# A change to a kernel

A Trainium2 kernel in Tile for eight cores. Each change is traced through the code before it is run; then its result is given, and at the end why.

## The inputs

From the reference program:

~~~python
D_MODEL = 1024
BATCH = 1
SEQ = 1024
DEPTH = 2
N_A_LAYERS = DEPTH // 2
N_B_LAYERS = DEPTH - N_A_LAYERS
GLA_HEADS = 4
GLA_DK = D_MODEL // 2
GLA_DV = D_MODEL
GLA_HK = GLA_DK // GLA_HEADS
GLA_HV = GLA_DV // GLA_HEADS
GLA_GATE_RANK = 16
GLA_GATE_NORM = 16.0
GLA_CHUNK = 64
DIFF_HEADS = 8
DIFF_HD = D_MODEL // (2 * DIFF_HEADS)
DIFF_VD = 2 * DIFF_HD
DIFF_QK = DIFF_HEADS * 2 * DIFF_HD
DIFF_V = DIFF_HEADS * DIFF_VD
Q_BLOCK = 128
ROPE_THETA = 10000.0
D_FF = 2816
CONV_WIDTH = 3
EPS = 1e-6
kernel_name = 'yoco_gla_diffattn_convffn'
_drawn_inputs = setup_float32
def setup_float32(seed: int = 0) -> dict:
    key = jax.random.key(0)
    ks = jax.random.split(key, 24)
    def nrm(k, shape, scale):
        return jax.random.normal(k, shape, jnp.float32) * scale
    def gain(k, shape):
        return 1.0 + 0.02 * jax.random.normal(k, shape, jnp.float32)
    D = D_MODEL
    return {
        'x': nrm(ks[0], (BATCH, SEQ, D), 1.0),
        'attn_norm_w': gain(ks[1], (DEPTH, D)),
        'ffn_norm_w': gain(ks[2], (DEPTH, D)),
        'gla_w_qkvg': nrm(ks[3], (N_A_LAYERS, D, 2 * GLA_DK + 2 * GLA_DV), D ** -0.5),
        'gla_w_gk1': nrm(ks[4], (N_A_LAYERS, D, GLA_GATE_RANK), D ** -0.5),
        'gla_w_gk2': nrm(ks[5], (N_A_LAYERS, GLA_GATE_RANK, GLA_DK), GLA_GATE_RANK ** -0.5),
        'gla_b_gk': nrm(ks[6], (N_A_LAYERS, GLA_DK), 0.1),
        'gla_onorm_w': gain(ks[7], (N_A_LAYERS, GLA_HV)),
        'gla_w_o': nrm(ks[8], (N_A_LAYERS, GLA_DV, D), GLA_DV ** -0.5),
        'kv_norm_w': gain(ks[9], (D,)),
        'w_kv': nrm(ks[10], (D, DIFF_QK + DIFF_V), D ** -0.5),
        'diff_w_q': nrm(ks[11], (N_B_LAYERS, D, DIFF_QK), D ** -0.5),
        'diff_lambda': nrm(ks[12], (N_B_LAYERS, 4, DIFF_HD), 0.1),
        'diff_subln_w': gain(ks[13], (N_B_LAYERS, DIFF_VD)),
        'diff_w_o': nrm(ks[14], (N_B_LAYERS, DIFF_V, D), DIFF_V ** -0.5),
        'ffn_w_in': nrm(ks[15], (DEPTH, D, 2 * D_FF), D ** -0.5),
        'ffn_conv_w': nrm(ks[16], (DEPTH, CONV_WIDTH, 2 * D_FF), CONV_WIDTH ** -0.5),
        'ffn_conv_b': nrm(ks[17], (DEPTH, 2 * D_FF), 0.02),
        'ffn_w_out': nrm(ks[18], (DEPTH, D_FF, D), D_FF ** -0.5),
        'final_norm_w': gain(ks[19], (D,)),
    }
def setup_float32(seed=0):
    import zlib
    import numpy as np
    out = dict(_drawn_inputs(seed))
    spreads = {}
    factors = {'ffn_norm_w': 2.716,
     'gla_onorm_w': 3.798,
     'kv_norm_w': 3.954,
     'diff_subln_w': 5.78,
     'final_norm_w': 2.83}
    for name, (base, spread) in spreads.items():
        noise = np.random.default_rng([zlib.crc32(name.encode()), seed]).standard_normal(out[name].shape)
        drawn = base * np.exp(spread * noise) if base else spread * noise
        out[name] = __import__('jax').numpy.asarray(drawn.astype(out[name].dtype))
    for name, factor in factors.items():
        out[name] = (out[name] * factor).astype(out[name].dtype)
    return out
def setup_inputs():
    return {k: jnp.asarray(v).astype(jnp.bfloat16) for k, v in setup_float32(0).items()}
~~~

## The kernel

This version passes the check below.

~~~python
import math
from contextlib import ExitStack
import ml_dtypes
import numpy as np
import concourse.bass as bass
from concourse import mybir
BF = mybir.dt.bfloat16
F32 = mybir.dt.float32
FR = mybir.dt.float32r
HF = mybir.dt.float16
ACTF = mybir.ActivationFunctionType
ALU = mybir.AluOpType
AX = mybir.AxisListType
G8 = [list(range(8))]
S = 1024
FF = 2816
FC = 352
TM = (128, 128, 96)
EPS = 1e-6
LAM_INIT = 0.8 - 0.6 * math.exp(-0.3 * 1)
NEG = -1e30
PIECES = ((0, 1), (1, 2), (2, 4), (4, 8))
def input_shard_spec():
    return {
        "x": (None, ("core_a", "core_b", "hbm"), None),
        "gla_w_gk2": (None, None, ("core_a", "core_b")),
        "gla_b_gk": (None, ("core_a", "core_b")),
        "gla_onorm_w": (None, "hbm"),
        "diff_w_q": (None, None, ("core_a", "core_b", "hbm")),
    }
def _consts():
    bf = ml_dtypes.bfloat16
    ident = np.eye(128, dtype=np.float32)
    negones = -np.ones((128, 128), np.float32)
    q = np.arange(128)
    mask_qk = np.where(q[None, :] > q[:, None], NEG, 0.0)
    mask_kq = mask_qk.T.copy()
    perm = np.zeros((128, 128), np.float32)
    for m in range(128):
        if m % 64 < 32:
            perm[m + 32, m] = -1.0
        else:
            perm[m - 32, m] = 1.0
    gmask = (q[:, None] <= q[None, :]).astype(np.float32)
    cm = np.concatenate([ident, negones, mask_qk, mask_kq, perm, gmask], axis=1).astype(bf)
    pos = np.arange(S, dtype=np.float32)
    inv = (10000.0 ** (-np.arange(0, 64, 2, dtype=np.float32) / 64)).astype(np.float32)
    f = pos[:, None] * inv[None, :]
    emb = np.concatenate([f, f, f, f], axis=-1)
    rope = np.concatenate([np.cos(emb).T, np.sin(emb).T], axis=1).astype(np.float32)
    return np.ascontiguousarray(cm), np.ascontiguousarray(rope)
def kernel(tc, ins, outs):
    nc = tc.nc
    with nc.allow_low_precision(reason="bf16 activations"), ExitStack() as es:
        with tc.manual_schedule(engines={mybir.EngineType.PE}):
            _body(tc, nc, ins, outs[0], es)
def _body(tc, nc, ins, out, es):
    pid = nc.sync.partition_id()
    cm_np, rope_np = _consts()
    cm_d = nc.inline_tensor(cm_np, name="cm_const")
    rope_d = nc.inline_tensor(rope_np, name="rope_const")
    V, A, P, T = nc.vector, nc.scalar, nc.gpsimd, nc.tensor
    A.preload_act_table_set("softplus")
    wp = es.enter_context(tc.tile_pool(name="wp", bufs=1))
    act = es.enter_context(tc.tile_pool(name="act", bufs=1))
    def after(dma, ins_):
        tc.add_manual_dep(dma.ins, ins_.ins.name,
                          mybir.DependencyInfo(mybir.DependencyClass.Sync, mybir.DependencyReason.DATA),
                          reason="pace load")
    def kview(ap):
        return ap.rearrange("(k p) n -> p k n", p=128)
    x_own = wp.tile([128, 1024], BF, name="x_own")
    nc.sync.dma_start(out=x_own[:], in_=ins["x"][0])
    cm = wp.tile([128, cm_np.shape[1]], BF, name="cm")
    nattn = wp.tile([128, 1024], BF, name="nattn")
    A.dma_start(out=nattn[:], in_=ins["attn_norm_w"][0:1, :].to_broadcast([128, 1024]))
    A.dma_start(out=cm[:, 0:128], in_=cm_d[:, 0:128])
    ident = cm[:, 0:128]
    negones = cm[:, 128:256]
    mask_qk = cm[:, 256:384]
    mask_kq = cm[:, 384:512]
    perm = cm[:, 512:640]
    gmask = cm[:, 640:768]
    wq_d = kview(ins["gla_w_qkvg"][0])
    hoff = (pid >> 1) * 128
    wvg = wp.tile([128, 8, 144], BF, name="wvg")
    wraw = wp.tile([128, 3, 8, 128], BF, name="wraw", tag="wqkv")
    nc.sync.dma_start(out=wvg[:, :, 128:144], in_=kview(ins["gla_w_gk1"][0]))
    nc.sync.dma_start(out=wvg[:, :, 0:128], in_=wq_d[:, :, bass.ds(pid * 128 + 1024, 128)])
    rows = wp.tile([19, 128], BF, name="rows")
    wgk2 = wp.tile([16, 128], BF, name="wgk2")
    nc.sync.dma_start(out=rows[8:9, :], in_=ins["gla_b_gk"][:, :])
    nc.sync.dma_start(out=rows[9:10, :], in_=ins["gla_onorm_w"][:, :])
    nc.sync.dma_start(out=rows[10:11, :], in_=ins["diff_subln_w"][:, :])
    nc.sync.dma_start(out=rows[0:8, :], in_=ins["attn_norm_w"][1:2, :].rearrange("l (k p) -> (l k) p", p=128))
    nc.sync.dma_start(out=rows[11:19, :], in_=ins["kv_norm_w"][:].rearrange("(k p) -> k p", p=128))
    nc.sync.dma_start(out=wgk2[:], in_=ins["gla_w_gk2"][0])
    def load_wo(src, dep=None):
        t = wp.tile([128, 8, 1024], BF, name="wo", tag="wo", bufs=1)
        v = kview(src)
        for j in range(4):
            d = nc.sync.dma_start(out=t[:, 2 * j:2 * j + 2], in_=v[:, 2 * j:2 * j + 2])
            if dep is not None:
                after(d, dep)
        return t
    def load_win(l, dep=None):
        t = wp.tile([128, 8, 2 * FC], BF, name="win", tag="win", bufs=1)
        v = kview(ins["ffn_w_in"][l])
        for j in range(2):
            for half in (1, 0):
                d = nc.sync.dma_start(out=t[:, 4 * j:4 * j + 4, half * FC:(half + 1) * FC],
                                      in_=v[:, 4 * j:4 * j + 4, bass.ds(pid * FC + half * FF, FC)])
                if dep is not None:
                    after(d, dep)
        return t
    def load_wout(l, deps=(None, None, None)):
        t = wp.tile([128, 3, 8, 1024], BF, name="wout", tag="wout", bufs=1)
        v = ins["ffn_w_out"][l].rearrange("(r q) n -> q r n", q=FC)
        def piece(j, dep=None):
            m = TM[j]
            for r in range(4):
                d = nc.sync.dma_start(out=t[0:m, j, 2 * r:2 * r + 2], in_=v[j * 128:j * 128 + m, 2 * r:2 * r + 2])
                if dep is not None:
                    after(d, dep)
        return t, piece
    crow = wp.tile([8, 2, FC], BF, name="crow")
    nrows = wp.tile([128, 2, 1024], BF, name="nrows")
    def gla_loads(dep):
        after(nc.sync.dma_start(out=wraw[:, 1], in_=wq_d[:, :, bass.ds(hoff + 512, 128)]), dep)
        after(nc.sync.dma_start(out=wraw[:, 0], in_=wq_d[:, :, bass.ds(hoff, 128)]), dep)
        after(nc.sync.dma_start(out=wraw[:, 2], in_=wq_d[:, :, bass.ds(pid * 128 + 2048, 128)]), dep)
        after(nc.sync.dma_start(out=cm[:, 128:], in_=cm_d[:, 128:]), dep)
        wo = load_wo(ins["gla_w_o"][0], dep)
        for half in range(2):
            c0 = pid * FC + half * FF
            after(nc.sync.dma_start(out=crow[0:6, half, :],
                                    in_=ins["ffn_conv_w"][:, :, bass.ds(c0, FC)].rearrange("l j c -> (l j) c")), dep)
            after(nc.sync.dma_start(out=crow[6:8, half, :], in_=ins["ffn_conv_b"][:, bass.ds(c0, FC)]), dep)
        after(nc.sync.dma_start(out=nrows[:], in_=ins["ffn_norm_w"][:, :].unsqueeze(0).to_broadcast([128, 2, 1024])), dep)
        return wo, load_win(0, dep)
    wz = wp.tile([128, 512], BF, name="wz")
    V.memset(wz[:], 0.0)
    def warm(ps_ap, n, rhs=None):
        for _ in range(n):
            T.matmul(ps_ap, wz[:, 0:128], wz[:] if rhs is None else rhs, start=True, stop=True)
    def small(name, w=1, dt=F32):
        return act.tile([128, w], dt, name=name, tag="small%d" % w, bufs=8 if w < 16 else 1)
    def f4(name, shape=(128, 1024), dt=F32):
        return act.tile(list(shape), dt, name=name, tag="f4", bufs=7)
    def b2(name, shape=(128, 1024)):
        return act.tile(list(shape), BF, name=name, tag="b2", bufs=7)
    mhalf = wp.tile([128, 8], F32, name="mhalf")
    P.memset(mhalf[:], -0.5)
    epsc = wp.tile([128, 8], F32, name="epsc")
    P.memset(epsc[:], EPS)
    ones_col = wp.tile([128, 1], BF, name="ones_col")
    V.memset(ones_col[:], 1.0)
    mark = {}
    def halves(h):
        return [x[:] for x in h] if isinstance(h, list) else [h[:, 0:512], h[:, 512:1024]]
    def rstd_halves(h, dummy=None, mid=(2, 4), then=None):
        ss = small("ss", 2)
        for half in range(2):
            junk = b2("junk")
            A.activation(junk[:, 0:512], halves(h)[half], ACTF.Square, scale=1.0 / 32,
                         accum_out=ss[:, half:half + 1])
            if dummy is not None:
                warm(dummy, mid[half], junk[:, 0:512])
        if then is not None:
            then()
        r = small("r")
        V.tensor_scalar(r[:], ss[:, 0:1], EPS, ss[:, 1:2], ALU.add, ALU.add)
        P.tensor_tensor(r[:], r[:], mhalf[:, 0:1], ALU.pow)
        return r
    def norm_allgather(h, w, dummy, pX, tail=5, pre=3, mid=(2, 4), pieces=PIECES):
        hw = f4("hw", dt=FR)
        rd = act.tile([128, 128], FR, name="rd", bufs=1)
        mine = act.tile([128, 8, 128], HF, name="mine", tag="b2", bufs=7)
        every = act.tile([128, 8, 8, 128], HF, name="every", tag="big", bufs=2)
        def weighted(half):
            hs = slice(half * 512, half * 512 + 512)
            if w is None:
                V.tensor_copy(hw[:, hs], halves(h)[half])
            else:
                V.tensor_mul(hw[:, hs], halves(h)[half], w[:, hs])
        if pre:
            warm(dummy, pre)
        with tc.manual_schedule(engines={mybir.EngineType.DVE}):
            weighted(0)
            r = rstd_halves(h, dummy, mid, lambda: weighted(1))
            V.tensor_scalar(rd[:], ident, r[:], None, ALU.mult)
        with tc.collective(replica_groups=G8, shared_outs=[every[:]], sems=len(pieces)) as cc:
            tps = []
            for n, (a, b) in enumerate(pieces):
                again = n == 2 and pieces is PIECES
                tp = tps[0] if again else pX("tp", (128, 4, 128))
                tps.append(tp)
                o = 2 if again else 0
                for k in range(a, b):
                    T.matmul(tp[:, k - a + o, :], hw[:, k * 128:(k + 1) * 128], rd[:], start=True, stop=True)
                js = slice(a, b)
                mark["mine"] = (V.tensor_copy if n % 2 == 0 else A.copy)(mine[:, js], tp[:, o:o + b - a, :])
                inc = cc.remote_dma_broadcast_einops(every[:, :, js, :], mine[:, js, :], remote_sem=cc.sems[n],
                                                     repeat="R p k t -> S p R k t")
                cc.wait_inc(cc.sems[n], inc, acquire=[every[:, :, js, :]])
        if tail:
            warm(dummy, tail)
        return every
    def mm_group(tiles, every, halves_last=False):
        first = None
        for j, (a, b) in enumerate(PIECES):
            pairs = [(x, half) for x in tiles for half in range(2)]
            if j == len(PIECES) - 1 and halves_last:
                pairs = [(x, half) for half in range(2) for x in tiles]
            for (psum, w, m), half in pairs:
                for k in range(a, b):
                    i = T.matmul(psum[0:m, half * 512:(half + 1) * 512], w[:, k, :],
                                 every[:, half * 4:(half + 1) * 4, k, :], start=(k == 0), stop=(k == 7))
                    if j == len(PIECES) - 1 and first is None:
                        first = i
        return first
    ps_es = ExitStack()
    ps = ps_es.enter_context(tc.tile_pool(name="ps0", bufs=1, space=bass.MemoryType.PSUM))
    def pA(name, shape=(128, 512), dt=F32):
        return ps.tile(list(shape), dt, name=name, tag="A", bufs=8)
    pB = pA
    vec = wp.tile([128, 19], F32, name="vec")
    cvec = wp.tile([128, 2, 3, 8], F32, name="cvec")
    nbgk = wp.tile([128, 1], F32, name="nbgk")
    def hsl(half):
        return slice(half * 512, half * 512 + 512)
    vt = act.tile([128, 8, 144], BF, name="vt")
    rmask = f4("rmask")
    dec = act.tile([128, 16], F32, name="dec")
    dk = act.tile([128, 8, 2], F32, name="dk")
    stb = act.tile([128, 8, 128], BF, name="stb")
    pay = act.tile([128, 8, 65], F32, name="pay", tag="hT0", bufs=1)
    payb = pay[:].bitcast(BF)
    bd = b2("bd", (128, 8, 128))
    with tc.manual_schedule(engines={mybir.EngineType.DVE, mybir.EngineType.Activation, mybir.EngineType.Pool}):
        kp = [pA("kp") for _ in range(2)]
        qp = [pA("qp") for _ in range(2)]
        warm(kp[0][:], 8)
        P.memset(rmask[:], 1.0)
        P.memset(rmask[:].rearrange("p (n c) -> p n c", c=64)[:, :, 0:1], 0.0)
        pieces0 = ((0, 2), (2, 4), (4, 6), (6, 8))
        every = norm_allgather(x_own, nattn, kp[0][:], pA, tail=0, pre=0, mid=(2, 2), pieces=pieces0)
        wo0, win0 = gla_loads(mark["mine"])
        vpb = pA("vpb", (128, 19), BF)
        T.transpose(vpb[:], rows[:], ident[0:19, 0:19])
        V.tensor_copy(vec[:], vpb[:])
        V.tensor_scalar(nbgk[:], vec[:, 8:9], -1.0, None, ALU.mult)
        warm(kp[0][:], 6)
        t1 = b2("t1")
        k_in = b2("k_in")
        k_end = b2("k_end")
        q_in = b2("q_in")
        q_in2 = b2("q_in2")
        sp = f4("sp")
        bcum = f4("bcum")
        eb = f4("eb")
        enb = f4("enb")
        st = act.tile([128, 8, 128], F32, name="st", tag="big", bufs=2)
        vps = [pA("vps", (128, 3, 144)) for _ in range(3)]
        def v_mm(i, a, b):
            for k in range(a, b):
                m = T.matmul(vps[i // 3][:, i % 3, :], every[:, i, k, :], wvg[:, k, :],
                             start=(k == 0 and i % 3 == 0), stop=(k == 7 and (i % 3 == 2 or i == 7)),
                             skip_group_check=True)
            return m
        def proj(psum, c, half, a, b):
            for k in range(a, b):
                T.matmul(psum[half][:], wraw[:, c, k, :], every[:, half * 4:(half + 1) * 4, k, :],
                         start=(k == 0), stop=(k == 7))
        def vcopy(eng, g, lo, hi):
            n = 3 if g < 2 else 2
            (eng.copy if eng is A else eng.tensor_copy)(vt[:, 3 * g:3 * g + n, lo:hi], vps[g][:, 0:n, lo:hi])
        def gate_t1(g):
            t1p = pB("t1p", (128, 512), BF)
            for i in range(4):
                T.transpose(t1p[0:16, i * 128:(i + 1) * 128], vt[:, 4 * g + i, 128:144], ident)
            V.tensor_copy(t1[0:16, hsl(g)], t1p[0:16, :])
        def gate_z(g):
            z = pB("z", (128, 512))
            T.matmul(z[:], wgk2[:], t1[0:16, hsl(g)], start=True, stop=True)
            A.activation(sp[:, hsl(g)], z[:], ACTF.Softplus, scale=-1.0, bias=nbgk[:])
        def scan(g):
            V.tensor_tensor_scan(bcum[:, hsl(g)], rmask[:, hsl(g)], sp[:, hsl(g)], 0.0, ALU.mult, ALU.add)
        for a, b in pieces0[:-1]:
            for i in range(8):
                v_mm(i, a, b)
        a, b = pieces0[-1]
        for i in range(8):
            v_mm(i, a, b)
            if i in (2, 5, 7):
                vcopy(V, i // 3, 128, 144)
                vcopy(A, i // 3, 0, 128)
        proj(kp, 1, 0, 0, 2)
        gate_t1(0)
        gate_t1(1)
        proj(kp, 1, 0, 2, 5)
        gate_z(0)
        gate_z(1)
        scan(0)
        scan(1)
        proj(kp, 1, 0, 5, 8)
        proj(kp, 1, 1, 0, 8)
        proj(qp, 0, 0, 0, 8)
        proj(qp, 0, 1, 0, 8)
        bl = bcum[:].rearrange("p (n c) -> p n c", c=64)[:, :, 63]
        A.activation(dec[:], bl, ACTF.Exp, scale=-1.0 / 16)
        A.activation(dk[:, :, 1], dec[:].rearrange("p (i o) -> p i o", o=2)[:, :, 1], ACTF.Copy)
        d2 = dec[:].rearrange("p (i o) -> p i o", o=2)
        V.tensor_mul(dk[:, :, 0], d2[:, :, 0], d2[:, :, 1])
        for half in range(2):
            A.activation(enb[:, hsl(half)], bcum[:, hsl(half)], ACTF.Exp, scale=1.0 / 16)
            A.activation(eb[:, hsl(half)], bcum[:, hsl(half)], ACTF.Exp, scale=-1.0 / 16)
        def kend(half, eng):
            hs = hsl(half)
            eng.tensor_mul(k_end[:, hs].rearrange("p (n c) -> p n c", c=64),
                         k_in[:, hs].rearrange("p (n c) -> p n c", c=64),
                         dk[:, 4 * half:4 * half + 4, :].rearrange("p i o -> p (i o)").unsqueeze(2).to_broadcast([128, 8, 64]))
        def qpart(half, part=None):
            hs = hsl(half)
            def v4(ap):
                return ap[:, hs].rearrange("p (i o c) -> p i o c", o=2, c=64)
            for o in range(2):
                if part not in (None, o):
                    continue
                V.scalar_tensor_tensor(v4(q_in2 if o == 0 else q_in)[:, :, o, :],
                                       qp[half][:].rearrange("p (i o c) -> p i o c", o=2, c=64)[:, :, o, :], 128.0 ** -0.5,
                                       v4(eb)[:, :, o, :], ALU.mult, ALU.mult)
            if part in (None, 2):
                P.tensor_mul(v4(q_in2)[:, :, 1, :], v4(q_in)[:, :, 1, :],
                         dec[:, 8 * half:8 * half + 8].rearrange("p (i o) -> p i o", o=2)[:, :, 0:1]
                         .to_broadcast([128, 4, 64]))
        def ke_xpose(half):
            tp = pB("ketp", (128, 4, 128), BF)
            for j in range(4):
                i = 4 * half + j
                T.transpose(tp[:, j, :], k_end[:, i * 128:(i + 1) * 128], ident)
            A.copy(keT[:, 4 * half:4 * half + 4], tp[:])
        def scores(half):
            sps = pB("sps", (128, 4, 128))
            for j in range(4):
                t0 = (4 * half + j) * 128
                T.matmul(sps[0:64, j, :], k_in[:, t0:t0 + 64], q_in2[:, t0:t0 + 128], start=True, stop=True)
                T.matmul(sps[64:128, j, 0:64], k_in[:, t0 + 64:t0 + 128], q_in2[:, t0:t0 + 64], start=True, stop=True)
                T.matmul(sps[64:128, j, 64:128], k_in[:, t0 + 64:t0 + 128], q_in[:, t0 + 64:t0 + 128], start=True, stop=True)
            return sps
        def mask(half, sps):
            bs = slice(4 * half, 4 * half + 4)
            V.tensor_mul(bd[:, bs, :], sps[:], gmask.unsqueeze(1).to_broadcast([128, 4, 128]))
        def contrib(half):
            cps = pB("cps", (128, 4, 128))
            for j in range(4):
                i = 4 * half + j
                if i < 7:
                    T.matmul(cps[:, j, :], keT[:, i, :], vt[:, i, 0:128], start=True, stop=True)
            return cps
        def state(half, j, cps):
            i = 4 * half + j
            if i == 0:
                V.tensor_copy(st[:, 1, :], cps[:, 0, :])
            else:
                V.scalar_tensor_tensor(st[:, i + 1, :], st[:, i, :], dk[:, i, 0:1], cps[:, j, :], ALU.mult, ALU.add)
            A.copy(stb[:, i + 1, :], st[:, i + 1, :])
        def gates_out(half):
            A.activation(gr[:, hsl(half)], gp[half][:], ACTF.Silu)
        def out_half(half, dummy):
            op = pA("op")
            for j in range(4):
                i = 4 * half + j
                T.matmul(op[:, j * 128:(j + 1) * 128], vt[:, i, 0:128], bd[:, i, :], start=True, stop=(i == 0))
                if i > 0:
                    T.matmul(op[:, j * 128:(j + 1) * 128], stb[:, i, :], q_in2[:, i * 128:(i + 1) * 128],
                             start=False, stop=True)
            hs = hsl(half)
            A.activation(sq[:, hs], op[:], ACTF.Square)
            V.scalar_tensor_tensor(payb[:, 4 * half:4 * half + 4, 0:128], op[:].rearrange("p (s t) -> p s t", t=128),
                                   vec[:, 9:10], gr[:, hs].rearrange("p (s t) -> p s t", t=128), ALU.mult, ALU.mult)
            return dummy
        def out_ss(half, dummy):
            ssp = pB("ssp", (128, 4))
            warm(dummy[:], 2)
            for j in range(4):
                i = 4 * half + j
                T.matmul(ssp[:, j:j + 1], sq[:, i * 128:(i + 1) * 128], ones_col[:], start=True, stop=True)
            V.tensor_copy(pay[:, 4 * half:4 * half + 4, 64:65], ssp[:].unsqueeze(2))
        for half in range(2):
            V.tensor_mul(k_in[:, hsl(half)], kp[half][:], enb[:, hsl(half)])
            kend(half, V if half == 0 else P)
        gr = f4("gr")
        sq = b2("sq")
        keT = b2("keT", (128, 8, 128))
        gp = [pA("gp"), pA("gp")]
        def g_mm(half, ks):
            for k in ks:
                T.matmul(gp[half][:], wraw[:, 2, k, :], every[:, half * 4:(half + 1) * 4, k, :],
                         start=(k == 0), stop=(k == 7))
        g_mm(0, range(8))
        ke_xpose(0)
        g_mm(1, range(0, 4))
        c0 = contrib(0)
        qpart(0)
        ke_xpose(1)
        s0 = scores(0)
        g_mm(1, range(4, 8))
        gates_out(0)
        state(0, 0, c0)
        qpart(1, 0)
        state(0, 1, c0)
        qpart(1, 1)
        state(0, 2, c0)
        qpart(1, 2)
        state(0, 3, c0)
        c1 = contrib(1)
        s1 = scores(1)
        state(1, 0, c1)
        mask(0, s0)
        state(1, 1, c1)
        mask(1, s1)
        state(1, 2, c1)
        gates_out(1)
        wps0 = pA("wps")
        out_half(0, wps0)
        warm(wps0[:], 2)
        out_half(1, wps0)
        out_ss(0, wps0)
        out_ss(1, wps0)
        warm(wps0[:], 7)
    wout0, wout0_piece = load_wout(0)
    ps_es.close()
    ps_es = ExitStack()
    ps = ps_es.enter_context(tc.tile_pool(name="ps0b", bufs=1, space=bass.MemoryType.PSUM, reuse_waits="tile"))
    def pA(name, shape=(128, 512), dt=F32):
        return ps.tile(list(shape), dt, name=name, tag="A", bufs=8)
    ys = [pA("y") for _ in range(6)]
    h1p = [pA("h1p") for _ in range(2)]
    warm(ys[0][:], 4)
    rx = act.tile([128, 8, 65], F32, name="rx", tag="hx0", bufs=1)
    with tc.collective(replica_groups=G8, shared_outs=[rx[:]], sems=1) as cc:
        inc = cc.remote_dma_broadcast_einops(rx[:], pay[:], remote_sem=cc.sems[0], rearrange="R p S f -> S p R f")
        cc.wait_inc(cc.sems[0], inc, acquire=[rx[:]])
    cvp = h1p[0][:].bitcast(BF)[:, 0:48].rearrange("p (a b c) -> p a b c", a=2, b=3)
    for half in range(2):
        for t in range(3):
            T.transpose(cvp[0:TM[t], half, t, :], crow[:, half, t * 128:t * 128 + TM[t]], ident[0:8, 0:8])
    V.tensor_copy(cvec[:, :, 0:2], cvp[:, :, 0:2])
    V.tensor_copy(cvec[0:96, :, 2], cvp[0:96, :, 2])
    rxb = rx[:].bitcast(BF)
    s4 = small("s4", 4)
    dgs = f4("dgs", (128, 4, 128), FR)
    ysb = act.tile([128, 4, 1024], FR, name="ysb", tag="big", bufs=2)
    ssr = rx[:, :, 64].rearrange("p (h o) -> p h o", o=2)
    with tc.manual_schedule(engines={mybir.EngineType.DVE, mybir.EngineType.Activation}):
        V.tensor_add(s4[:], ssr[:, :, 0], ssr[:, :, 1])
        V.tensor_scalar(s4[:], s4[:], 1.0 / 256, EPS, ALU.mult, ALU.add)
        P.tensor_tensor(s4[:], s4[:], mhalf[:, 0:4], ALU.pow)
        for h in range(4):
            for half in range(2):
                n = 2 * h + half
                if n >= 6:
                    ys.append(pA("y"))
                hs = slice(half * 512, half * 512 + 512)
                for kk in range(2):
                    i = T.matmul(ys[n][:], rxb[:, 2 * h + kk, 0:128], wo0[:, 2 * h + kk, hs], start=(kk == 0),
                                 stop=(kk == 1))
                    if n == 0 and kk == 0:
                        wout0_piece(0, i)
                (V.tensor_copy if half else A.copy)(ysb[:, h, hs], ys[n][:])
            if h == 1:
                V.tensor_mul(dgs[:], ident.unsqueeze(1).to_broadcast([128, 4, 128]),
                             s4[:].unsqueeze(2).to_broadcast([128, 4, 128]))
        for half in range(2):
            hs = slice(half * 512, half * 512 + 512)
            T.matmul(h1p[half][:], ident, x_own[:, hs], start=True, stop=False)
        for h in range(4):
            for half in range(2):
                hs = slice(half * 512, half * 512 + 512)
                T.matmul(h1p[half][:], dgs[:, h, :], ysb[:, h, hs], start=False, stop=(h == 3))
    ps_es.close()
    ps_es = ExitStack()
    ps = ps_es.enter_context(tc.tile_pool(name="ps0c", bufs=1, space=bass.MemoryType.PSUM, reuse_waits="tile"))
    def pA(name, shape=(128, 1024), dt=F32):
        return ps.tile(list(shape), dt, name=name, tag="A", bufs=4)
    def ffn(l, h, win, load_out, mid=None):
        first = pA("up")
        every = norm_allgather(h, nrows[:, l], first[:, 0:512], pA)
        if isinstance(h, list):
            hp = h
            h = act.tile([128, 1024], F32, name="h1", tag="h", bufs=2)
            for half in range(2):
                A.copy(h[:, half * 512:half * 512 + 512], hp[half][:])
        hT = [act.tile([128, 8, 128], BF, name="hT%d" % t, tag="hT%d" % t, bufs=1) for t in range(3)]
        P.memset(hT[2][TM[2]:128], 0.0)
        hx = [act.tile([128, 8, 128], BF, name="hx%d" % t, tag="hx%d" % t, bufs=1) for t in range(3)]
        ups = {}
        def up(half, t):
            ups[half, t] = first if (half, t) == (1, 0) else pA("up")
            c0 = half * FC + t * 128
            return ups[half, t], win[:, :, c0:c0 + TM[t]], TM[t]
        def cv(half, kind, t):
            return cvec[0:TM[t], half, t, (6 + l if kind == 3 else 3 * l + kind):(6 + l if kind == 3 else 3 * l + kind) + 1]
        gs = {}
        def conv(half, t, n=1):
            u = ups[half, t]
            m = TM[t]
            c = f4("c")
            if half == 1:
                gs[t] = f4("g")
            w = 1024 // n
            for b in range(n):
                lo, hi = b * w, (b + 1) * w
                A.activation(c[0:m, lo:hi], u[0:m, lo:hi], ACTF.Identity, bias=cv(half, 3, t), scale=cv(half, 2, t))
                for d in (1, 2):
                    l0 = max(lo, d)
                    V.scalar_tensor_tensor(c[0:m, l0:hi], u[0:m, l0 - d:hi - d], cv(half, 2 - d, t), c[0:m, l0:hi],
                                           ALU.mult, ALU.add)
                if half == 1:
                    A.activation(gs[t][0:m, lo:hi], c[0:m, lo:hi], ACTF.Silu)
                else:
                    V.tensor_mul(hT[t][0:m].rearrange("p a b -> p (a b)")[:, lo:hi], c[0:m, lo:hi], gs[t][0:m, lo:hi])
        def send(t):
            with tc.collective(replica_groups=G8, shared_outs=[hx[t][:]], sems=1) as cc:
                inc = cc.remote_dma_broadcast_einops(hx[t][:], hT[t][:], remote_sem=cc.sems[0],
                                                     rearrange="R p S f -> S p R f")
                cc.wait_inc(cc.sems[0], inc, acquire=[hx[t][:]])
        got = mm_group([up(1, 0), up(0, 0), up(1, 1)], every)
        wout = load_out(got)
        conv(1, 0)
        conv(0, 0)
        send(0)
        conv(1, 1)
        mm_group([up(0, 1)], every)
        conv(0, 1)
        send(1)
        mm_group([up(1, 2)], every)
        conv(1, 2)
        mm_group([up(0, 2)], every)
        conv(0, 2, n=2)
        send(2)
        yp = [pA("yp", (128, 512)) for _ in range(2)]
        warm(yp[0][:], 3)
        h2 = act.tile([128, 1024], F32, name="h2", tag="h", bufs=2)
        def out_mm(t, r, half):
            hs = slice(half * 512, half * 512 + 512)
            return T.matmul(yp[half][:], hx[t][0:TM[t], r, :], wout[0:TM[t], t, r, hs], start=(t == 0 and r == 0),
                     stop=(t == 2 and r == 7))
        for t in range(2):
            for r in range(8):
                for half in range(2):
                    out_mm(t, r, half)
        for half in range(2):
            hs = slice(half * 512, half * 512 + 512)
            for r in range(8):
                i = out_mm(2, r, half)
                if mid is not None and r == 0 and half == 0:
                    mid(i)
            V.tensor_add(h2[:, hs], yp[half][:], h[:, hs])
        return h2
    wkvq = wp.tile([128, 3, 8, 128], BF, name="wkvq", tag="wqkv")
    rope = []
    lamp = wp.tile([128, 4, 64], BF, name="lamp")
    def ffn0_loads(dep):
        wout0_piece(1, dep)
        wout0_piece(2, dep)
        wkv_d = kview(ins["w_kv"])
        after(nc.sync.dma_start(out=wkvq[:, 0], in_=wkv_d[:, :, bass.ds(pid * 128, 128)]), dep)
        after(nc.sync.dma_start(out=wkvq[:, 1], in_=wkv_d[:, :, bass.ds(pid * 128 + 1024, 128)]), dep)
        after(nc.sync.dma_start(out=wkvq[:, 2], in_=kview(ins["diff_w_q"][0])), dep)
        after(nc.sync.dma_start(out=lamp[:], in_=ins["diff_lambda"][0].unsqueeze(0).to_broadcast([128, 4, 64])), dep)
        return wout0
    def rope_loads(dep):
        for a in range(2):
            rope.append(f4("rope"))
            after(nc.sync.dma_start(out=rope[a][:], in_=rope_d[:, a * 1024:(a + 1) * 1024]), dep)
    h2 = ffn(0, h1p, win0, ffn0_loads, rope_loads)
    for k in range(8):
        P.tensor_scalar(wkvq[:, 0, k], wkvq[:, 0, k], vec[:, 11 + k:12 + k], 1.0, ALU.mult, ALU.mult)
        P.tensor_scalar(wkvq[:, 1, k], wkvq[:, 1, k], vec[:, 11 + k:12 + k], 1.0, ALU.mult, ALU.mult)
        P.tensor_scalar(wkvq[:, 2, k], wkvq[:, 2, k], vec[:, k:k + 1], 1.0, ALU.mult, ALU.mult)
    ps_es.close()
    ps_es = ExitStack()
    ps = ps_es.enter_context(tc.tile_pool(name="psq", bufs=1, space=bass.MemoryType.PSUM, reuse_waits="tile"))
    def pB(name, shape=(128, 512), dt=F32):
        return ps.tile(list(shape), dt, name=name, tag="B", bufs=4)
    first_b = pB("first_b")
    warm(first_b[:], 1)
    kps = [ps.tile([128, 512], F32, name="kps", tag="A", bufs=4) for _ in range(2)]
    qps = [ps.tile([128, 512], F32, name="qps", tag="A", bufs=4) for _ in range(2)]
    every = norm_allgather(h2, None, kps[0][:], pB)
    got = None
    raws, t1s = {}, {}
    def raw(p, scale, half):
        raws[half, scale] = b2("raw")
        A.activation(raws[half, scale][:, 0:512], p[half][:], ACTF.Copy, scale=scale)
    def qk_mm(p, c, half, a, b):
        for k in range(a, b):
            i = T.matmul(p[half][:], wkvq[:, c, k, :], every[:, half * 4:(half + 1) * 4, k, :],
                         start=(k == 0), stop=(k == 7))
        return i
    def rot_mm(scale, half, rot):
        T.matmul(rot[:], perm, raws[half, scale][:, 0:512], start=True, stop=True)
        return rot
    for j, (a, b) in enumerate(PIECES[:-1]):
        for half in range(2):
            qk_mm(kps, 0, half, a, b)
            qk_mm(qps, 2, half, a, b)
    a, b = PIECES[-1]
    got = qk_mm(kps, 0, 0, a, b)
    qk_mm(qps, 2, 0, a, b)
    raw(kps, 1.0, 0)
    raw(qps, 0.125, 0)
    qk_mm(kps, 0, 1, a, b)
    rots0 = [rot_mm(1.0, 0, pB("rot")), None]
    qk_mm(qps, 2, 1, a, b)
    rots0[1] = rot_mm(0.125, 0, pB("rot"))
    wo1 = load_wo(ins["diff_w_o"][0], got)
    win1 = load_win(1, got)
    wout1, wout1_piece = load_wout(1)
    for j in range(3):
        wout1_piece(j, got)
    fnw = wp.tile([128, 1024], BF, name="fnw")
    after(nc.sync.dma_start(out=fnw[:], in_=ins["final_norm_w"][:].unsqueeze(0).to_broadcast([128, 1024])), got)
    lprod = small("lprod", 128)
    V.tensor_mul(lprod[:].rearrange("p (a b) -> p a b", a=2), lamp[:, 0::2, :], lamp[:, 1::2, :])
    lsum = small("lsum", 2)
    V.tensor_reduce(lsum[:], lprod[:].rearrange("p (a b) -> p a b", a=2), AX.X, ALU.add)
    lexp = small("lexp", 2)
    A.activation(lexp[:], lsum[:], ACTF.Exp)
    nlam = wp.tile([128, 1], F32, name="nlam")
    V.tensor_sub(nlam[:], lexp[:, 1:2], lexp[:, 0:1])
    V.tensor_scalar(nlam[:], nlam[:], -LAM_INIT, None, ALU.add)
    subw = wp.tile([128, 1], F32, name="subw")
    V.tensor_scalar(subw[:], vec[:, 10:11], 1.0 - LAM_INIT, None, ALU.mult)
    kT = act.tile([128, 1024], BF, name="kT", tag="hT0", bufs=1)
    qT = act.tile([128, 1024], BF, name="qT", tag="hT2", bufs=1)
    vext = act.tile([128, 8, 129], BF, name="vext", tag="hx2", bufs=1)
    pay2 = act.tile([128, 8, 128], BF, name="pay2", tag="hT1", bufs=1)
    order = [1, 0, 2, 3, 4, 5, 6, 7]
    hand = {mybir.EngineType.DVE, mybir.EngineType.Activation, mybir.EngineType.Pool}
    vt4 = [None, None]
    def rope_a(p, scale, half):
        hs = slice(half * 512, half * 512 + 512)
        t1s[half, scale] = f4("rt1")
        V.scalar_tensor_tensor(t1s[half, scale][:, 0:512], p, scale, rope[0][:, hs], ALU.mult, ALU.mult)
    def rope_b(scale, half, rot):
        hs = slice(half * 512, half * 512 + 512)
        V.tensor_mul(t1s[half, scale][:, 512:1024], rot[:], rope[1][:, hs])
    def rope_c(scale, half, dst, eng):
        hs = slice(half * 512, half * 512 + 512)
        t = t1s[half, scale]
        eng.tensor_add(dst[:, hs], t[:, 0:512], t[:, 512:1024])
    def vproj(i, pool=None):
        g = i // 4
        if i % 4 == 0:
            vt4[g] = pB("vps") if pool is None else pool.tile([128, 512], F32, name="vps", tag="O", bufs=2)
        for k in range(8):
            T.matmul(vt4[g][:, (i % 4) * 128:(i % 4) * 128 + 128], every[:, i, k, :], wkvq[:, 1, k, :],
                     start=(k == 0), stop=(k == 7))
        if i % 4 == 3:
            A.copy(vext[:, 4 * g:4 * g + 4, 0:128], vt4[g][:].rearrange("p (a b) -> p a b", a=4))
    mxs, Os, ocs, rs = {}, {}, {}, {}
    def units(qb):
        nk = qb + 1
        return [(0, min(4, nk))] + ([(4, nk)] if nk > 4 else [])
    def do_S(qb):
        qs = slice(qb * 128, qb * 128 + 128)
        un = units(qb)
        mx = small("mx", 4)
        for ci, (b0, b1) in enumerate(un):
            w = (b1 - b0) * 128
            s_ps = psx.tile([128, 2, 512], F32, name="s_ps", tag="ST", bufs=3)
            last = b1 == qb + 1
            for c in range(2):
                cp = slice(64 * c, 64 * c + 64)
                T.matmul(s_ps[:, c, 0:w], qT[cp, qs], kT[cp, b0 * 128:b1 * 128], start=True, stop=not last)
            if last:
                for c in range(2):
                    T.matmul(s_ps[:, c, w - 128:w], ident, mask_qk, start=False, stop=True)
            V.tensor_reduce(mx[:, 2 * ci:2 * ci + 2], s_ps[:, :, 0:w], AX.X, ALU.max)
        if len(un) == 2:
            V.tensor_max(mx[:, 0:2], mx[:, 0:2], mx[:, 2:4])
        dg = act.tile([128, 2, 128], BF, name="dg", bufs=3)
        (P if len(un) == 2 else V).tensor_mul(dg[:], ident.unsqueeze(1).to_broadcast([128, 2, 128]),
                                              mx[:, 0:2].unsqueeze(2).to_broadcast([128, 2, 128]))
        mxs[qb] = dg
    def do_T(qb, b0, b1):
        qs = slice(qb * 128, qb * 128 + 128)
        w = b1 - b0
        dg = mxs[qb]
        t_ps = psx.tile([128, 2, 4, 128], F32, name="t_ps", tag="ST", bufs=3)
        for c in range(2):
            T.matmul(t_ps[:, c, 0:w, :], negones, dg[:, c].unsqueeze(1).to_broadcast([128, w, 128]),
                     start=True, stop=False)
        for kb in range(b0, b1):
            ks = slice(kb * 128, kb * 128 + 128)
            for c in range(2):
                cp = slice(64 * c, 64 * c + 64)
                T.matmul(t_ps[:, c, kb - b0, :], kT[cp, ks], qT[cp, qs], start=False,
                         stop=(kb == b1 - 1 and kb != qb))
        if b1 == qb + 1:
            for c in range(2):
                T.matmul(t_ps[:, c, w - 1, :], ident, mask_kq, start=False, stop=True)
        pT = act.tile([128, 2, 4, 128], BF, name="pT", tag="b2", bufs=7)
        A.activation(pT[:, :, 0:w, :], t_ps[:, :, 0:w, :], ACTF.Exp)
        return pT
    def do_AV(qb, b0, b1, pT):
        if b0 == 0:
            Os[qb] = psx.tile([128, 2, 129], F32, name="o_ps", tag="O", bufs=2)
        o_ps = Os[qb]
        last = b1 == qb + 1
        for c in range(2):
            for kb in range(b0, b1):
                T.matmul(o_ps[:, c, :], pT[:, c, kb - b0, :], vext[:, kb, :],
                         start=(kb == 0 and c == 0), stop=(last and c == 1 and kb == b1 - 1),
                         skip_group_check=True)
        if last:
            rho = small("rho", 2)
            V.reciprocal(rho[:, 0:1], o_ps[:, 1, 128:129])
            V.scalar_tensor_tensor(rho[:, 0:1], o_ps[:, 0, 128:129], nlam[:], rho[:, 0:1], ALU.mult, ALU.mult)
            oc = act.tile([128, 128], F32, name="oc", bufs=4)
            V.tensor_copy(oc[:], o_ps[:, 0, 0:128])
            V.scalar_tensor_tensor(oc[:], o_ps[:, 1, 0:128], rho[:, 0:1], oc[:], ALU.mult, ALU.add)
            V.tensor_scalar(rho[:, 1:2], o_ps[:, 0, 128:129], EPS ** 0.5, None, ALU.mult)
            ocs[qb] = (oc, rho)
    def fin_b(qb):
        oc, rho = ocs[qb]
        jk = act.tile([128, 128], BF, name="jk", bufs=2)
        r = small("ra")
        if qb == order[7]:
            V.scalar_tensor_tensor(jk[:], oc[:], 1.0 / 128, oc[:], ALU.mult, ALU.mult, accum_out=r[:])
        else:
            A.activation(jk[:], oc[:], ACTF.Square, scale=128.0 ** -0.5, accum_out=r[:])
        V.scalar_tensor_tensor(r[:], rho[:, 1:2], rho[:, 1:2], r[:], ALU.mult, ALU.add)
        P.tensor_tensor(r[:], r[:], mhalf[:, 0:1], ALU.pow)
        rs[qb] = r
    def fin_c(qb):
        on = act.tile([128, 128], BF, name="on", bufs=4)
        A.activation(on[:], ocs[qb][0][:], ACTF.Copy, scale=rs[qb][:])
        ocs[qb] = on
    def fin_d(qb):
        onT = psx.tile([128, 128], BF, name="onT", tag="O", bufs=2)
        T.transpose(onT[:], ocs[qb][:], ident)
        A.activation(pay2[:, qb, :], onT[:], ACTF.Copy, scale=subw[:])
    with tc.manual_schedule(engines=hand):
        V.memset(vext[:, :, 128:129], 1.0)
        rope_a(kps[0][:], 1.0, 0)
        rope_a(qps[0][:], 0.125, 0)
        rope_b(1.0, 0, rots0[0])
        rope_b(0.125, 0, rots0[1])
        rope_c(1.0, 0, kT, P)
        rope_c(0.125, 0, qT, V)
        raw1 = f4("raw1")
        A.copy(raw1[:, 0:512], kps[1][:])
        A.activation(raw1[:, 512:1024], qps[1][:], ACTF.Copy, scale=0.125)
        for i in range(4):
            vproj(i)
        ps_es.close()
        ps_es = ExitStack()
        psx = ps_es.enter_context(tc.tile_pool(name="ps1", bufs=1, space=bass.MemoryType.PSUM, reuse_waits="tile"))
        raw1b = b2("raw1b")
        A.copy(raw1b[:], raw1[:])
        do_S(order[0])
        t1s[1, 1.0], t1s[1, 0.125] = f4("rt1"), f4("rt1")
        P.tensor_mul(t1s[1, 1.0][:, 0:512], raw1[:, 0:512], rope[0][:, 512:1024])
        P.tensor_mul(t1s[1, 0.125][:, 0:512], raw1[:, 512:1024], rope[0][:, 512:1024])
        pend, fin = None, []
        def second_half():
            for n, (scale, dst) in enumerate(((1.0, kT), (0.125, qT))):
                rot = psx.tile([128, 512], F32, name="rot1", tag="O", bufs=2)
                T.matmul(rot[:], perm, raw1b[:, n * 512:(n + 1) * 512], start=True, stop=True)
                rope_b(scale, 1, rot)
                rope_c(scale, 1, dst, P if n == 0 else V)
        for n, qb in enumerate(order):
            if n + 1 < 8:
                do_S(order[n + 1])
            if n == 0:
                second_half()
            if n == 2:
                for i in range(4, 8):
                    vproj(i, psx)
            un = units(qb)
            for u, (b0, b1) in enumerate(un):
                pT = do_T(qb, b0, b1)
                if u == 0 and n >= 3:
                    fin_d(order[n - 3])
                if pend is not None:
                    do_AV(*pend)
                pend = (qb, b0, b1, pT)
            if n >= 1:
                fin_b(order[n - 1])
            if n >= 2:
                fin_c(order[n - 2])
        do_AV(*pend)
        dm = psx.tile([128, 2, 512], F32, name="dm", tag="ST", bufs=3)
        fin_d(order[5])
        fin_c(order[6])
        fin_b(order[7])
        fin_d(order[6])
        warm(dm[:, 0], 7)
        fin_c(order[7])
        fin_d(order[7])
    ps_es.close()
    ps_es = ExitStack()
    ps = ps_es.enter_context(tc.tile_pool(name="ps2", bufs=1, space=bass.MemoryType.PSUM, reuse_waits="tile"))
    def pA(name, shape=(128, 1024), dt=F32):
        return ps.tile(list(shape), dt, name=name, tag="A", bufs=4)
    rx2 = act.tile([128, 8, 128], BF, name="rx2", tag="hx1", bufs=1)
    with tc.collective(replica_groups=G8, shared_outs=[rx2[:]], sems=1) as cc:
        inc = cc.remote_dma_broadcast_einops(rx2[:], pay2[:], remote_sem=cc.sems[0], rearrange="R p S f -> S p R f")
        cc.wait_inc(cc.sems[0], inc, acquire=[rx2[:]])
    wps = [pA("wps1", (128, 512)) for _ in range(2)]
    warm(wps[0][:], 6)
    h3 = act.tile([128, 1024], F32, name="h3", tag="h", bufs=2)
    for half in range(2):
        hs = slice(half * 512, half * 512 + 512)
        for k in range(8):
            T.matmul(wps[half][:], rx2[:, k, :], wo1[:, k, hs], start=(k == 0), stop=(k == 7))
        V.tensor_add(h3[:, hs], wps[half][:], h2[:, hs])
    h4 = ffn(1, h3, win1, lambda dep: wout1)
    r = rstd_halves(h4)
    fin = b2("fin")
    fe = act.tile([128, 8, 1024], BF, name="fe", tag="big", bufs=2)
    ov = out[0].rearrange("(r p) f -> p r f", p=128)
    with tc.collective(replica_groups=G8, shared_outs=[fe[:]], sems=4) as cc:
        for j in range(4):
            js = slice(j * 256, j * 256 + 256)
            V.scalar_tensor_tensor(fin[:, js], h4[:, js], r[:], fnw[:, js], ALU.mult, ALU.mult)
            inc = cc.remote_dma_broadcast_einops(fe[:, :, js], fin[:, js], remote_sem=cc.sems[j],
                                                 repeat="R p f -> S p R f")
            cc.wait_inc(cc.sems[j], inc, acquire=[fe[:, :, js]])
            (nc.sync if j % 2 == 0 else nc.scalar).dma_start(out=ov[:, :, js], in_=fe[:, :, js])
    ps_es.close()
~~~

## The check

Each version is built for the chip and then run in the instruction-level simulator with its race detector on. The run must end, and the outputs must be finite and agree with the reference within bounds. A version can fail by a data race, a semaphore race, a deadlock, NaN or inf, wrong values, a read of memory that it has not written, or a refusal by the build. The simulator fills memory that was never written with NaN and refuses most reads of bytes that still belong to an earlier tile. Tile gives a tile its slot at its first write; tiles of one tag take their slots in the order in which the code first writes them, while other ready work may be reordered; a deadlock over slots is found when the kernel is built.

## Change 1, to the kernel above

~~~diff
--- before.py
+++ after.py
@@ -4,6 +4,7 @@
 import numpy as np
 import concourse.bass as bass
 from concourse import mybir
+from concourse.libnrt import PhysicalAddress, get_dma_mask_from_physical, logical_to_physical_core_id
 BF = mybir.dt.bfloat16
 F32 = mybir.dt.float32
 FR = mybir.dt.float32r
@@ -824,12 +825,20 @@
     fin = b2("fin")
     fe = act.tile([128, 8, 1024], BF, name="fe", tag="big", bufs=2)
     ov = out[0].rearrange("(r p) f -> p r f", p=128)
+    cols = [slice(j * 256, j * 256 + 256) for j in range(4)]
+    for js in cols:
+        V.scalar_tensor_tensor(fin[:, js], h4[:, js], r[:], fnw[:, js], ALU.mult, ALU.mult)
     with tc.collective(replica_groups=G8, shared_outs=[fe[:]], sems=4) as cc:
-        for j in range(4):
-            js = slice(j * 256, j * 256 + 256)
-            V.scalar_tensor_tensor(fin[:, js], h4[:, js], r[:], fnw[:, js], ALU.mult, ALU.mult)
-            inc = cc.remote_dma_broadcast_einops(fe[:, :, js], fin[:, js], remote_sem=cc.sems[j],
-                                                 repeat="R p f -> S p R f")
-            cc.wait_inc(cc.sems[j], inc, acquire=[fe[:, :, js]])
-            (nc.sync if j % 2 == 0 else nc.scalar).dma_start(out=ov[:, :, js], in_=fe[:, :, js])
+        for arm in tc.SwitchCoreId([mybir.EngineType.Pool, mybir.EngineType.SP], n=512):
+            rank = arm.logical % 8
+            phys = [logical_to_physical_core_id(arm.logical - rank + c, arm.node_id_4, trn_type="TRN2") for c in range(8)]
+            to = PhysicalAddress.from_phys(phys[0])
+            masks = [get_dma_mask_from_physical(p, phys[0]) for p in phys]
+            for js, sem in zip(cols, cc.sems):
+                cc.remote_dma(fe[:, rank, js], fin[:, js], remote_sem=sem, pid=to.pnc, routing_id=to.rid,
+                              dma_engine_mask=masks[rank])
+            if rank == 0:
+                for js, sem in zip(cols, cc.sems):
+                    cc.wait_inc(sem, sum(m.bit_count() for m in masks), acquire=[fe[:, :, js]])
+                    nc.sync.dma_start(out=ov[:, :, js], in_=fe[:, :, js])
     ps_es.close()
~~~

### Trace

1. The diff, hunk by hunk.
 - Import hunk: three names from `concourse.libnrt`. No buffer is touched.
 - `cols`: four slices of 256 columns, 0:256, 256:512, 512:768 and 768:1024.
 - The four `V.scalar_tensor_tensor` into `fin[:, js]` move ahead of the collective, with the same operands.
 - The broadcast into `fe[:, :, js]` is removed. `tc.SwitchCoreId` over Pool and SP replaces it, with `cc.remote_dma` of `fin[:, js]` into `fe[:, rank, js]` of the core at `phys[0]`, on `cc.sems[j]`.
 - `cc.wait_inc` and the store to `ov` now stand under `if rank == 0`, and all four stores are on `nc.sync`.

2. Operands of the moved vector work. `fin` is a [128, 1024] bf16 tile of tag "b2". `h4` is fp32 SBUF, `r` is a [128, 1] fp32 tile from `rstd_halves`, and `fnw` is a [128, 1024] bf16 tile loaded in the psq phase. All were operands of the same instruction before. Does moving them out of the collective lose a wait? The producers of `h4`, `r` and `fnw` stay in front, and Tile generates semaphores from tile accesses. All four pieces of `fin` are written before any arm, so each send depends on its piece. Nothing is left unwritten.

3. Space and slots. No tile is added. `fe` is 8 × 1024 × 2 = 16384 bytes per partition, tag "big", bufs 2. Writers of that tag in code order are the first `every`, `st`, `ysb`, ffn 0's `every`, the psq `every`, ffn 1's `every` and `fe`. Position 7 takes the slot freed by position 5, the psq `every`, last read by `vproj(4..7)`. Could a peer's bytes land at core 0 while those reads are open? `shared_outs=[fe[:]]` is unchanged, and the collective still opens on all eight cores, so its readiness exchange for `fe` stays. The psq reads also lie before the `rx2` exchange and ffn 1's exchanges, all of which precede any `fin`. That access is closed.

4. Addresses. The arms run with `arm.logical`. For logical 0, `rank` = 0 and `phys` lists the physical ids of logical 0..7. For logical 5, `rank` = 5, `arm.logical - rank` = 0, and the same eight ids result. For logical 15, `rank` = 7 and the base is 8, again the group's own first core. So `to` names the first core of the group in every arm. Rank c writes `fe[:, c, js]`, 128 partitions × 256 bf16, the same shape as `fin[:, js]`. The removed pattern `S p R f` put sender R in dimension 1 of `fe`, and `ov` has `p r f` with r the 128-row group. Since `x` is sharded along dim 1, rank r holds rows 128r to 128r+127. Order and shape agree.

5. Overlap at core 0. Eight senders times four pieces are 32 writes, and each names a distinct (rank, js) box of `fe`: rank 0 piece 0 is row 0, columns 0:256; rank 3 piece 2 is row 3, columns 512:768; rank 7 piece 3 is row 7, columns 768:1024. No byte is written twice, so no pair of writes races.

6. Semaphore counts. Each send for piece j from rank c uses `masks[c]`. Does the increment equal the mask's population count? The wait at rank 0 is `sum(m.bit_count() for m in masks)`, one term for each of the eight senders, its own included. The Trainium skill's DMA page says that each participating engine's last descriptor posts a strongly ordered +1 landing after that engine's data. With one +1 per selected engine, the sum is reached only when all eight senders' engines have landed, so the wait cannot pass early. Each piece has its own semaphore, so piece 1's increments cannot fill piece 0's wait. How `cc.remote_dma` pads an increment is not printed; the code's count matches the engine rule just cited.

7. Waits on the other cores. Ranks 1 to 7 have no `wait_inc` and receive no data. Could they wait for ever? Their arms issue four sends from `fin`, which is already written. Rank 0's wait depends on eight sends, none of which depends on rank 0's wait. No cycle exists. Could a semaphore be left nonzero on ranks 1 to 7? All data increments target core 0 alone.

8. Core 0's stores. `cc.wait_inc(... acquire=[fe[:, :, js]])` stands before `nc.sync.dma_start` of that same box, and SP is among the switched engines. The read of `fe[:, :, js]` covers ranks 0 to 7 for these columns, all written by the eight sends. Transfers into `ov` are distinct column blocks. On other cores `fe` is never read, so unwritten bytes there are not touched.

9. `fin` lifetime. The sends read `fin` after the arms begin. Nothing later in the kernel allocates tag "b2", and `ps_es.close()` ends only PSUM. No write can overtake a send.

10. The output on ranks 1 to 7. Before, every core stored the full `ov`; now only rank 0 does. Is `out` on the other cores judged? The printed lines hold no output placement. If every core's copy were compared, seven would be unwritten. If the result is taken from the first core, the removed stores were redundant. The deciding lines are left out, and the verdict does not rest on them.

11. Transposes near remote traffic. The Trainium skill's hang page forbids X-bar DMA transposes beside remote writes. This code transposes only on TensorE, so that hazard is absent.

12. Weighing. The riskiest new access is core 0's read of `fe[:, :, js]`. It is closed by `cc.wait_inc(sem, sum(m.bit_count() for m in masks), ...)`, which counts every engine of all eight senders. The remaining doubt is the output left unwritten on seven cores, which would show as NaN if judged. No printed line produces a failure, so the forecast is a pass.

Verdict before the run: it passes the check (chance of passing: 62 in 100).

### Result

The version passed the check.

## Why change 1 passed

A near version read memory that it had not written, or went out of bounds:

~~~text
concourse.bass_interp.WorkerFailure: Worker process crashed during simulation: 3 (exit code 1), 4 (exit code 1), 6 (exit code 1), 7 (exit code 1), 8 (exit code 1)
Worker 3 raised RuntimeError: Attempt to read data for sbuf tensor fe_1954 (id: 214) accessed memory that's potentially conflicting with
- every_939 (line 180, id: 89)
(The other workers' errors are in this exception's `raised`, and on stderr.)
~~~

From that version to this one:

~~~diff
--- before.py
+++ after.py
@@ -830,5 +830,5 @@
         V.scalar_tensor_tensor(fin[:, js], h4[:, js], r[:], fnw[:, js], ALU.mult, ALU.mult)
     with tc.collective(replica_groups=G8, shared_outs=[fe[:]], sems=4) as cc:
-        for arm in tc.SwitchCoreId([mybir.EngineType.Pool], n=512):
+        for arm in tc.SwitchCoreId([mybir.EngineType.Pool, mybir.EngineType.SP], n=512):
             rank = arm.logical % 8
             phys = [logical_to_physical_core_id(arm.logical - rank + c, arm.node_id_4, trn_type="TRN2") for c in range(8)]
@@ -841,5 +841,4 @@
                 for js, sem in zip(cols, cc.sems):
                     cc.wait_inc(sem, sum(m.bit_count() for m in masks), acquire=[fe[:, :, js]])
-    for j, js in enumerate(cols):
-        (nc.sync if j % 2 == 0 else nc.scalar).dma_start(out=ov[:, :, js], in_=fe[:, :, js])
+                    nc.sync.dma_start(out=ov[:, :, js], in_=fe[:, :, js])
     ps_es.close()
~~~

The easiest place to break is the read of `fe`. All sends in every arm target `to`, built from `phys[0]`, so only the group's first core ever receives bytes in `fe`. On the other seven cores its slot still holds an earlier "big" tile. The closing line is `nc.sync.dma_start(out=ov[:, :, js], in_=fe[:, :, js])`, now inside `if rank == 0:`, so no other core reads `fe`. `mybir.EngineType.SP` in the `SwitchCoreId` list gives that queue an arm to issue it from.

On rank 0, `cc.wait_inc` by default only declares the count; the store is held because it reads the `acquire=` buffer. The count sums `m.bit_count()` over the eight senders, and each piece has its own semaphore, which all eight share.

The near version listed only Pool and issued the stores after the join, on every core. A read after the join waits for the largest count any arm announced, and the join itself raises the count on the cores whose arm announced none, so on those seven cores the wait is met although no data has come. Its message says the read of `fe_1954` touched bytes potentially conflicting with `every_939`: likely the psq `every`, by the order of the "big" tiles; the message gives a name, a line and an id, but not which call of `norm_allgather` made the tile. Workers 3, 4, 6, 7 and 8 crashed. The message shows the rule that decides the case: the simulator refuses most reads of another tile's bytes, this store's read of `fe` among them. That only the first core gets data comes from the code.

On a chip. No chip run of this version is shown, and a pass in the simulator leaves that open.

The trace in hindsight. Step 8 decided it: `On other cores `fe` is never read, so unwritten bytes there are not touched`. The near version's failure confirms that point. The outcome was reached by the right cause.

Step 10 left open whether seven unwritten `out` copies are judged; the pass shows that they do not fail the check. Step 6 rested on the unprinted increments of `cc.remote_dma`; the pass is consistent with the mask count. Step 3 rested partly on an unprinted readiness exchange, but its second reason, the `rx2` exchange after the `vproj` reads, stands on printed lines.

To carry over. When a broadcast is replaced by sends to one core, check that every read of the receive buffer sits inside that core's arm, and that the engine issuing the read is listed in the switch.
